# A change to a kernel

A Trainium2 kernel in raw Bass. Each change is traced through the code before it is run; then its result is given, and at the end why.

## The inputs

From the reference program:

~~~python
D_MODEL = 1024
BATCH = 1
SEQ = 1024
DEPTH = 2
DEC_BATCH = 8
DEC_SEQ = 8
PAST_LEN = 4096
PAGE_SIZE = 128
N_MIXERS = 2
N_ATT_LAYERS = (DEPTH + 1) // 2
N_SG_LAYERS = DEPTH // 2
HEAD_DIM = 128
N_HEADS = D_MODEL // HEAD_DIM
N_KV_HEADS = 2
GROUP = N_HEADS // N_KV_HEADS
IDX_HEADS = 4
IDX_DIM = 64
IDX_SCALE = (IDX_DIM ** -0.5) * (IDX_HEADS ** -0.5)
TOPK_MAX = 256
Q_BLOCK = 64
CHUNK = 128
SG_WIDTH = D_MODEL
SG_GROUPS = 8
SG_GROUP_DIM = SG_WIDTH // SG_GROUPS
D_FF = -(-8 * D_MODEL // (3 * 256)) * 256
ATT_SIZES = (N_HEADS * HEAD_DIM, N_KV_HEADS * HEAD_DIM, N_KV_HEADS * HEAD_DIM,
             IDX_HEADS * IDX_DIM, IDX_DIM, IDX_HEADS)
ATT_IN = sum(ATT_SIZES)
ATT_SPLITS = tuple(int(c) for c in np.cumsum(ATT_SIZES)[:-1])
EPS = 1e-6
kernel_name = "dsa_gmlp_hybrid_decode_step"
_drawn_inputs = setup_inputs
def setup_inputs(seed: int = 0) -> dict:
    key = jax.random.key(seed)
    ks = jax.random.split(key, 24)
    n_pages = PAST_LEN // PAGE_SIZE
    n_used = DEC_BATCH * n_pages
    n_pool = n_used + n_used // 4
    f32 = jnp.float32
    def nrm(k, shape, scale=1.0):
        return jax.random.normal(k, shape, f32) * scale
    perm = jax.random.permutation(ks[0], n_pool)
    page_table = perm[:n_used].reshape(DEC_BATCH, n_pages).astype(jnp.int32)
    return {
        "x_prompt": nrm(ks[1], (BATCH, SEQ, D_MODEL)),
        "x_sample": nrm(ks[2], (DEC_BATCH, DEC_SEQ, D_MODEL)),
        "cache_k": nrm(ks[3], (N_ATT_LAYERS, n_pool, PAGE_SIZE, N_KV_HEADS, HEAD_DIM)),
        "cache_v": nrm(ks[4], (N_ATT_LAYERS, n_pool, PAGE_SIZE, N_KV_HEADS, HEAD_DIM)),
        "cache_kidx": nrm(ks[5], (N_ATT_LAYERS, n_pool, PAGE_SIZE, IDX_DIM)),
        "page_table": page_table,
        "norm_mix": 1.0 + nrm(ks[6], (DEPTH, D_MODEL), 0.02),
        "norm_ffn": 1.0 + nrm(ks[7], (DEPTH, D_MODEL), 0.02),
        "att_w_in": nrm(ks[8], (N_ATT_LAYERS, D_MODEL, ATT_IN), D_MODEL ** -0.5),
        "att_q_norm": 1.0 + nrm(ks[9], (N_ATT_LAYERS, HEAD_DIM), 0.02),
        "att_k_norm": 1.0 + nrm(ks[10], (N_ATT_LAYERS, HEAD_DIM), 0.02),
        "att_w_out": nrm(ks[11], (N_ATT_LAYERS, N_HEADS * HEAD_DIM, D_MODEL), (N_HEADS * HEAD_DIM) ** -0.5),
        "sg_w_in": nrm(ks[12], (N_SG_LAYERS, D_MODEL, 2 * SG_WIDTH), D_MODEL ** -0.5),
        "sg_v_norm": 1.0 + nrm(ks[13], (N_SG_LAYERS, SG_WIDTH), 0.02),
        "sg_w_s": nrm(ks[14], (N_SG_LAYERS, SG_GROUPS, CHUNK, CHUNK), CHUNK ** -0.5),
        "sg_b_s": 1.0 + nrm(ks[15], (N_SG_LAYERS, SG_GROUPS, CHUNK), 0.1),
        "sg_w_out": nrm(ks[16], (N_SG_LAYERS, SG_WIDTH, D_MODEL), SG_WIDTH ** -0.5),
        "ffn_w_gu": nrm(ks[17], (DEPTH, D_MODEL, 2 * D_FF), D_MODEL ** -0.5),
        "ffn_w_down": nrm(ks[18], (DEPTH, D_FF, D_MODEL), D_FF ** -0.5),
    }
def setup_inputs(seed=0):
    import zlib
    import numpy as np
    out = dict(_drawn_inputs(seed))
    spreads = {}
    factors = {'norm_ffn': 2.799, 'att_q_norm': 8.0, 'sg_v_norm': 7.514, 'sg_b_s': 3.913}
    for name, (base, spread) in spreads.items():
        noise = np.random.default_rng([zlib.crc32(name.encode()), seed]).standard_normal(out[name].shape)
        drawn = base * np.exp(spread * noise) if base else spread * noise
        out[name] = __import__('jax').numpy.asarray(drawn.astype(out[name].dtype))
    for name, factor in factors.items():
        out[name] = (out[name] * factor).astype(out[name].dtype)
    return out
~~~

## The kernel

This version passes the check below. Parts that the changes do not touch are left out, as marked.

~~~python
from contextlib import ExitStack
import numpy as np
import concourse.bass as bass
from concourse import mybir
F32 = mybir.dt.float32
F32R = mybir.dt.float32r
BF16 = mybir.dt.bfloat16
I32 = mybir.dt.int32
ALU = mybir.AluOpType
ACT = mybir.ActivationFunctionType
AX = mybir.AxisListType
P = 128
D = 1024
KT = D // P
SEQ = 1024
NB, NQ = 8, 8
NS = NB * NQ
TOK = SEQ + NS
PAST, PAGE = 4096, 128
PAGES = PAST // PAGE
POOL = NB * PAGES + NB * PAGES // 4
HD = 128
NH, NKV = 8, 2
GR = NH // NKV
IH, ID = 4, 64
# ... lines 26 to 28 left out
EPS = 1e-6
ATT_SCALE = HD ** -0.5
IDX_SCALE = (ID ** -0.5) * (IH ** -0.5)
# ... lines 32 to 37 stand in the diff
SP_OFF = {i: sum((j + 1) * P for j in SP_TILES if j < i) for i in SP_TILES}
SP_W = sum((j + 1) * P for j in SP_TILES)
MP_OFF = {i: sum((j + 1) * P for j in range(i)) for i in range(SEQ // P)}
MP_W = sum((j + 1) * P for j in range(SEQ // P))
SS_W = PAST + NS
UNITS = 4
UK = PAST // UNITS // P
ROWS = PAGE // UK
class Scope:
    def __init__(self, nc, name):
        self.nc, self.name, self.ctx, self.sems = nc, name, ExitStack(), []
# ... lines 49 to 55 left out
    def sb(self, name, shape, dtype=F32):
        return self.ctx.enter_context(self.nc.sbuf_tensor(f"{self.name}_{name}", shape, dtype))
    def ps(self, name, shape, dtype=F32):
        return self.ctx.enter_context(self.nc.psum_tensor(f"{self.name}_{name}", shape, dtype))
    def sem(self, name):
        s = self.ctx.enter_context(self.nc.semaphore(f"{self.name}_{name}"))
        self.sems.append(s)
        return s
    def block(self):
        return self.ctx.enter_context(self.nc.Block())
def in_pairs(eng, count, step):
    for s in range(2):
        step(s, 0, s, True)
    if count > 2:
# ... lines 70 to 102 stand in the diff
        for k in range(2, KT):
# ... lines 104 to 117 stand in the diff
            nc.vector.tensor_tensor(self.lo[:, k, :], self.scaled[k % 2], self.hi[:, k, :].bitcast(F32),
                                    ALU.subtract).then_inc(self.lo_ready, 1)
        for k in range(KT):
# ... lines 121 to 127 stand in the diff
class Weights:
    def __init__(self, S):
        self.raw, self.hi, self.lo = S.sb("w_raw", [P, 2, D]), S.sb("w_hi", [P, 2, D], F32R), S.sb("w_lo", [P, 2, D], F32R)
        self.loaded = [S.sem("w_loaded0"), S.sem("w_loaded1")]
# ... lines 132 to 152 stand in the diff
        @block.sync
        def _(sp):
            if norm:
                sp.dma_start(gain[:, :], norm[1].rearrange("(k p) -> p k", p=P)).then_inc(gain_loaded, 16)
            def load(n, r, s, first, tile=weight_tile):
                if not first:
                    sp.wait_ge(W.lo_ready, n - 1)
                tile(sp, n, W.raw[:, s, :].rearrange("p (k c) -> p k c", k=KT), W.loaded[s])
# ... lines 161 to 167 left out
        def _(act):
            def split(n, r, s, first):
                act.wait_ge(W.loaded[s], 16 * r + 16)
                if not first:
                    act.wait_ge(products, NC3 * (n - 1))
                nc.scalar.activation(W.hi[:, s, :], W.raw[:, s, :], ACT.Copy).then_inc(W.hi_ready, 1)
            def drain(n, r, s):
                if evacuate == "add":
                    return
                for c, (a, w) in enumerate(CHUNKS):
                    act.wait_ge(products, NC3 * n + c + 1)
# ... lines 179 to 195 left out
        def _(dve):
            def split(n, r, s):
                dve.wait_ge(W.hi_ready, n + 1)
                nc.vector.tensor_tensor(W.lo[:, s, :], W.raw[:, s, :], W.hi[:, s, :].bitcast(F32),
                                        ALU.subtract).then_inc(W.lo_ready, 1)
            def drain(n, r, s):
                if evacuate != "add":
                    return
                for c, (a, w) in enumerate(CHUNKS):
                    dve.wait_ge(products, NC3 * n + c + 1)
                    nc.vector.tensor_tensor(dest[:, n, a:a + w], banks[NC3 * s + c][:, 0:w],
                                            dest[:, n, a:a + w], ALU.add).then_inc(evacuated, 1)
            split(0, 0, 0)
            if norm:
                dve.wait_ge(gain_loaded, 16)
                N.vector(nc, dve)
            if source is not None:
                for k in range(KT):
                    dve.wait_ge(src_hi, k + 1)
                    nc.vector.tensor_tensor(lo[:, k, :], source[:, k, :], hi[:, k, :].bitcast(F32),
                                            ALU.subtract).then_inc(x_ready, 1)
            split(1, 0, 1)
            drain(0, 0, 0)
            with dve.Fori(1, count // 2) as r:
# ... lines 220 to 222 left out
                drain(2 * r, r, 0)
            drain(count - 1, count // 2 - 1, 1)
        @block.tensor
# ... lines 226 to 236 stand in the diff
                    for k in range(KT):
                        for j, (part, m) in enumerate(W.parts(s)):
                            last = nc.tensor.matmul(banks[NC3 * s + c][:, 0:w], part[:, k * P:(k + 1) * P],
                                                    x_parts[m][:, k, a:a + w],
                                                    start=(k == 0 and j == 0), stop=(k == KT - 1 and j == 2))
                    last.then_inc(products, 1)
            in_pairs(pe, count, step)
def ffn_stage(nc, name, xT, x_parts, gain_dram, w_gu, w_down, g):
    R = FT // 2
    hi, lo = x_parts
    gu = w_gu.rearrange("(k p) (n c) -> n p k c", p=P, c=P)
    dn = w_down.rearrange("(r t p) (h n) -> r h p t n", t=2, p=P, h=2)
# ... lines 249 to 260 stand in the diff
        chunks_before = lambda r: 12 + 36 * (r - 1)
        tiles_before = lambda r: 4 + 6 * (r - 1)
        drained_before = lambda r: 6 + 30 * (r - 1)
# ... lines 264 to 266 left out
        def _(sp):
            sp.dma_start(gain[:, :], gain_dram.rearrange("(k p) -> p k", p=P)).then_inc(gain_loaded, 16)
            def load(n, s, src, wait, k=KT):
                if wait:
                    sp.wait_ge(W.lo_ready, n - 1)
                sp.dma_start(W.raw[:, s, :].rearrange("p (k c) -> p k c", k=k), src).then_inc(W.loaded[s], 16)
# ... lines 273 to 326 left out
        def _(dve):
# ... lines 328 to 354 left out
            dve.wait_ge(gain_loaded, 16)
# ... lines 356 to 375 left out
            with dve.Fori(2, R) as r:
                rnd(r)
            split(tiles_before(R) + 1, 1)
            down(R, 0, chunks_before(R))
            down(R, 1, chunks_before(R))
# ... lines 381 to 388 stand in the diff
                    free(3 * j + c)
                    for k in range(KT):
                        for q, (part, m) in enumerate(W.parts(j)):
                            last = nc.tensor.matmul(banks[3 * j + c][:, 0:w], part[:, k * P:(k + 1) * P],
                                                    x_parts[m][:, k, a:a + w],
                                                    start=(k == 0 and q == 0), stop=(k == KT - 1 and q == 2))
                    last.then_inc(products, 1)
            def down(n, h, free):
                pe.wait_ge(W.lo_ready, n + 1)
                for e in range(12):
                    o, (a, w) = e // 3, CHUNKS[e % 3]
                    free(12 * h + e)
                    for t in range(2):
                        for q, (part, m) in enumerate(W.parts(h)):
                            last = nc.tensor.matmul(banks[e % 6][:, 0:w], part[:, t * 512 + o * P:t * 512 + (o + 1) * P],
# ... lines 404 to 411 stand in the diff
                n, d = tiles_before(r), drained_before(r)
                for j in range(2):
                    wide(n + j, j, lambda e: pe.wait_ge(drained, d - 6 + e + 1))
# ... lines 415 to 418 left out
                for j in range(2):
                    wide(n + 4 + j, j, lambda e: pe.wait_ge(drained, d + 18 + e + 1))
# ... lines 421 to 423 left out
def load_stage(nc, x_prompt, x_sample, xT, g):
    TILES = SEQ // P
    with Scope(nc, "load") as S:
# ... lines 427 to 429 left out
        zeroed, consts, turned, copied = S.sem("zeroed"), S.sem("consts"), S.sem("turned"), S.sem("copied")
# ... lines 431 to 434 left out
        def _(sp):
            def load(n, r, s, first):
                if not first:
# ... lines 438 to 440 left out
            sp.wait_ge(turned, 2 * (TILES - 1))
            sp.dma_start(x_nat[0:NS, 0, :], xs).then_inc(loaded[0], 16)
# ... lines 443 to 452 stand in the diff
        @block.tensor
        def _(pe):
            pe.wait_ge(consts, 2)
            def step(n, r, s, first, rows=P):
                pe.wait_ge(loaded[s], 16 * r + 16)
                for h in range(2):
                    if not first:
                        pe.wait_ge(copied, 2 * (n - 2) + h + 1)
                    for q in range(4):
                        k = 4 * h + q
                        last = nc.tensor.transpose(tr[2 * s + h][:, q * P:q * P + rows],
                                                   x_nat[0:rows, s, k * P:(k + 1) * P], g["ident"][0:rows, 0:rows])
                    last.then_inc(turned, 1)
# ... lines 466 to 468 left out
        def _(dve):
            def step(n, r, s, first, rows=P):
                for h in range(2):
                    dve.wait_ge(turned, 2 * n + h + 1)
                    nc.vector.tensor_copy(xT[:, 4 * h:4 * h + 4, n * P:n * P + rows] if isinstance(n, int)
                                          else xT[:, 4 * h:4 * h + 4, bass.ds(n * P, rows)],
                                          tr[2 * s + h][:, :].rearrange("p (q t) -> p q t", q=4)[:, :, 0:rows]
                                          ).then_inc(copied, 1)
            in_pairs(dve, TILES, step)
            step(TILES, TILES // 2, 0, False, NS)
def store_stage(nc, xT, y_prompt, y_sample, g):
# ... lines 480 to 482 left out
    with Scope(nc, "store") as S:
# ... lines 484 to 487 left out
        rows = lambda n: P if n < TILES - 1 else NS
        block = S.block()
        @block.tensor
        def _(pe):
            for n in range(TILES):
                for h in range(2):
                    if n >= 2:
                        pe.wait_ge(copied, 2 * (n - 2) + h + 1)
                    for q in range(4):
                        last = nc.tensor.transpose(tr[2 * (n % 2) + h][0:rows(n), q * P:(q + 1) * P],
                                                   xT[:, 4 * h + q, n * P:n * P + rows(n)], g["ident"][:, :])
                    last.then_inc(turned, 1)
# ... lines 500 to 512 left out
                sp.dma_start(yp[n] if n < TILES - 1 else ys, y_nat[0:rows(n), n % 2, :]).then_inc(stored[n % 2], 16)
            for s in range(2):
                sp.wait_ge(stored[s], 16 * ((TILES + 1 - s) // 2))
# ... lines 516 to 523 stand in the diff
        def _(sp):
            sp.dma_start(gain[:, :], gain_dram.rearrange("(k p) -> p k", p=P)).then_inc(gain_loaded, 16)
        @block.scalar
        def _(act):
            N.scalar(nc, act)
# ... lines 529 to 532 left out
        def _(dve):
            dve.wait_ge(gain_loaded, 16)
            N.vector(nc, dve)
def mix_stage(nc, uv, x_parts, w_s, b_s, sgv_out, g):
    hi, lo = x_parts
    TILES = SEQ // P
    steps = [(t, h) for t in range(TILES + 1) for h in range(2)]
    with Scope(nc, "mix") as S:
        ws_nat, wsT = S.sb("ws_nat", [P, KT, P]), S.sb("wsT", [P, KT, P])
        ws_small = S.sb("ws_small", [NS, KT, NS])
        bias, bias_small = S.sb("bias", [1, KT, P]), S.sb("bias_small", [1, KT, NB, NQ])
# ... lines 544 to 549 left out
        gated, hi_ready, lo_ready, stored = S.sem("gated"), S.sem("hi_ready"), S.sem("lo_ready"), S.sem("stored")
        rows = lambda t: P if t < TILES else NS
# ... lines 552 to 578 left out
        def _(pe):
            pe.wait_ge(ws_loaded, 16 * (2 + NB))
            for h in range(2):
                for q in range(4):
                    last = nc.tensor.transpose(mx[h][:, q * P:(q + 1) * P], ws_nat[:, 4 * h + q, :], g["ident"][:, :])
                last.then_inc(ws_turned, 1)
            def turn(i):
# ... lines 586 to 588 left out
                for q in range(4):
                    last = nc.tensor.transpose(tr[i % 2][0:rows(t), q * P:(q + 1) * P],
                                               uv[:, KT + 4 * h + q, t * P:t * P + rows(t)], g["ident"][:, :])
                last.then_inc(turned, 1)
            def mix(i):
# ... lines 594 to 598 left out
                for q in range(4):
# ... lines 600 to 604 left out
                    last = nc.tensor.matmul(out, g["ones"][0:1, :], row, start=False, stop=True)
# ... lines 606 to 614 left out
        def _(act):
# ... lines 616 to 621 left out
            def high(i):
# ... lines 623 to 625 left out
                nc.scalar.activation(hi[sl], uv[sl], ACT.Copy).then_inc(hi_ready, 1)
# ... lines 627 to 632 left out
        def _(dve):
# ... lines 634 to 637 left out
            def low(i):
# ... lines 639 to 641 left out
                nc.vector.tensor_tensor(lo[sl], uv[sl], hi[sl].bitcast(F32), ALU.subtract).then_inc(lo_ready, 1)
            for i, (t, h) in enumerate(steps):
                sl = (slice(None), slice(4 * h, 4 * h + 4), slice(t * P, t * P + rows(t)))
                dve.wait_ge(mixed, i + 1)
                nc.vector.tensor_tensor(uv[sl], mx[i % 2][:, :].rearrange("p (q t) -> p q t", q=4)[:, :, 0:rows(t)],
                                        uv[sl], ALU.mult).then_inc(gated, 1)
                if i:
                    low(i - 1)
            low(len(steps) - 1)
def head_norm_stage(nc, proj, q_gain, k_gain, g):
# ... lines 652 to 709 stand in the diff
    with Scope(nc, "rows") as S:
        k_nat, ki_nat = S.sb("k_nat", [P, 2, NKV * HD]), S.sb("ki_nat", [P, 2, ID])
        kv_tr, i_tr = [S.ps(f"kv{i}", [P, 512]) for i in range(2)], [S.ps(f"i{i}", [P, 512]) for i in range(2)]
        turned, copied = S.sem("turned"), S.sem("copied")
        stored = [S.sem("stored0"), S.sem("stored1")]
        rows = lambda n: P if n < TILES - 1 else NS
        block = S.block()
        @block.tensor
        def _(pe):
            for n in range(TILES):
# ... lines 720 to 723 left out
                    nc.tensor.transpose(kv_tr[n % 2][0:r, q * P:(q + 1) * P], proj[:, KTILE + q, sl], g["ident"][:, :])
                nc.tensor.transpose(i_tr[n % 2][0:r, 0:ID], proj[0:ID, KITILE, sl], g["ident"][0:ID, 0:ID])
                nc.tensor.transpose(i_tr[n % 2][0:r, ID:ID + IH], proj[0:IH, WITILE, sl],
                                    g["ident"][0:IH, 0:IH]).then_inc(turned, 1)
# ... lines 728 to 750 left out
def score_stage(nc, proj, wi_nat, cache_kidx, page_table, unit_row, Sp, Ss, g):
# ... lines 752 to 759 left out
    NT = PAST // P
    with Scope(nc, "score") as S:
# ... lines 762 to 773 left out
        part = [S.ps(f"part{i}", [P, 512]) for i in range(2)]
        wb = S.ps("wb", [P, 512])
        pt_loaded, rows_ready = S.sem("pt_loaded"), S.sem("rows_ready")
        iota_ready, idx_ready = S.sem("iota_ready"), S.sem("idx_ready")
        kx_loaded = [S.sem("kx_loaded0"), S.sem("kx_loaded1")]
        products, relu_ready, summed = S.sem("products"), S.sem("relu_ready"), S.sem("summed")
# ... lines 780 to 829 left out
            nc.tensor.matmul(wb[:, 0:NS * IH], g["ones"][0:IH, :], w_row[:, :, :, :].rearrange("p b q h -> p (b q h)"),
                             start=True, stop=True).then_inc(wb_ready, 1)
# ... lines 832 to 936 left out
        chain, counted, zeroed, sel_ready, masks = (S.sem(n) for n in ("chain", "counted", "zeroed", "sel_ready", "masks"))
# ... lines 938 to 998 left out
def prompt_attention_stage(nc, proj, v_nat, mp, g):
    steps = [(i, h) for i in range(SEQ // P) for h in range(NH)]
    n_steps = len(steps)
    width = lambda s: (steps[s][0] + 1) * P
# ... lines 1003 to 1007 left out
    with Scope(nc, "patt") as S:
        prob, probT = S.sb("prob", [P, 2, SEQ]), S.sb("probT", [P, 2, SEQ])
        top, ntop, total, rtotal = (S.sb(n, [P, 2]) for n in ("top", "ntop", "total", "rtotal"))
# ... lines 1011 to 1018 left out
        def _(pe):
            def scores(s):
# ... lines 1021 to 1023 left out
                for a in range(0, width(s), 512):
# ... lines 1025 to 1027 left out
                    last = nc.tensor.matmul(sc[s % 2][:, a:a + w], g["identb"][:, :], mp[:, MP_OFF[i] + a:MP_OFF[i] + a + w],
# ... lines 1029 to 1031 left out
            for s, (i, h) in enumerate(steps):
# ... lines 1033 to 1035 left out
                for j, (s2, a, n) in enumerate(groups):
# ... lines 1037 to 1040 left out
                    for t in range(n):
                        last = nc.tensor.transpose(tr[j % 2][:, t * P:(t + 1) * P], prob[:, s % 2, (a + t) * P:(a + t + 1) * P],
                                                   g["ident"][:, :])
                    last.then_inc(turned, 1)
# ... lines 1045 to 1048 left out
                for t in range(i + 1):
                    last = nc.tensor.matmul(out[s % 2][:, 0:P], v_nat[:, t, kv * HD:(kv + 1) * HD],
                                            probT[:, s % 2, t * P:(t + 1) * P], start=(t == 0), stop=(t == i))
                last.then_inc(pv_ready, 1)
        @block.vector
        def _(dve):
            def tops(s):
                e = s % 2
                dve.wait_ge(scored, s + 1)
                nc.vector.reduce_max(top[:, e:e + 1], sc[e][:, 0:width(s)], AX.X).then_inc(top_ready, 1)
# ... lines 1059 to 1065 stand in the diff
                if s + 1 < n_steps:
                    tops(s + 1)
                dve.wait_ge(exp_ready, s + 1)
                nc.vector.reciprocal(rtotal[:, e:e + 1], total[:, e:e + 1]).then_inc(rtotal_ready, 1)
                dve.wait_ge(rtotal_ready, s + 1)
                nc.vector.tensor_scalar(prob[:, e, 0:width(s)], prob[:, e, 0:width(s)], rtotal[:, e:e + 1], None,
                                        ALU.mult).then_inc(prob_ready, 1)
                if s >= 1:
                    j, hh = steps[s - 1]
                    dve.wait_ge(pv_ready, s)
                    nc.vector.tensor_copy(proj[:, QT + hh, j * P:(j + 1) * P], out[(s - 1) % 2][:, 0:P]).then_inc(out_ready, 1)
            j, hh = steps[-1]
            dve.wait_ge(pv_ready, n_steps)
            nc.vector.tensor_copy(proj[:, QT + hh, j * P:(j + 1) * P], out[(n_steps - 1) % 2][:, 0:P]).then_inc(out_ready, 1)
        @block.scalar
        def _(act):
            def exps(s):
                e = s % 2
                act.wait_ge(ntop_ready, s + 1)
                if s >= 2:
# ... lines 1086 to 1092 stand in the diff
                    exps(s + 1)
                for j, (s2, a, n) in enumerate(groups):
                    if s2 != s:
# ... lines 1096 to 1100 left out
def sample_attention_stage(nc, proj, v_nat, ms, unit_row, cache_k, cache_v, g):
# ... lines 1102 to 1104 left out
    NT = PAST // P + 1
# ... lines 1106 to 1108 left out
    with Scope(nc, "satt") as S:
        qs = S.sb("qs", [P, NB, NKV, GR, NQ])
        spread = S.sb("spread", [NS, NB, NH, NQ], BF16)
        K, V = S.sb("K", [P, 2, UW]), S.sb("V", [P, 2, UW])
        KT_ = S.sb("KT", [P, 2, 512])
        prob, probT = S.sb("prob", [P, PAST + NS]), S.sb("probT", [P, NT, P])
        o_rows = S.sb("o_rows", [P, P])
        top, ntop, total, rtotal = (S.sb(n, [P, 1]) for n in ("top", "ntop", "total", "rtotal"))
# ... lines 1117 to 1152 left out
        def _(pe):
# ... lines 1154 to 1164 left out
                    last = nc.tensor.transpose(tr[n % 2][:, q * P:(q + 1) * P], K[:, i % 2, at:at + HD], g["ident"][:, :])
# ... lines 1166 to 1176 left out
            def scores(b):
# ... lines 1178 to 1180 left out
                for n in range(QPB * b, QPB * (b + 1)):
# ... lines 1182 to 1189 left out
                    last = score(half, b, kv, KT_[:, n % 2, :], 512, use)
# ... lines 1191 to 1194 left out
                for kv in range(NKV):
                    last = score(half, b, kv, proj[:, KTILE + kv, SEQ:TOK], NS, use)
                last.then_inc(scored, 1)
            for pr in range(PAIRS):
# ... lines 1199 to 1203 left out
                for j in range(PG):
# ... lines 1205 to 1208 left out
                    for q in range(4 * j, min(4 * j + 4, NT)):
                        w = P if q < NT - 1 else NS
                        last = nc.tensor.transpose(tr[j % 2][0:w, (q % 4) * P:(q % 4 + 1) * P], prob[:, q * P:q * P + w],
# ... lines 1212 to 1216 left out
                for e in range(2 * UNITS):
# ... lines 1218 to 1220 left out
                    for kv in range(NKV):
                        r = 64 * half + 32 * kv
                        for t in range(UK):
                            last = nc.tensor.matmul(out[r:r + 32, 0:HD], probT[:, c * UK + t, r:r + 32],
                                                    V[:, i % 2, (t * NKV + kv) * HD:(t * NKV + kv + 1) * HD],
                                                    start=(c == 0 and t == 0), stop=False)
                    last.then_inc(v_used, 1)
                    if c == UNITS - 1:
                        for kv in range(NKV):
                            r = 64 * half + 32 * kv
                            last = nc.tensor.matmul(out[r:r + 32, 0:HD], probT[0:NS, NT - 1, r:r + 32],
                                                    v_nat[0:NS, SEQ // P, kv * HD:(kv + 1) * HD], start=False, stop=True)
                last.then_inc(pv_ready, 1)
                pe.wait_ge(o_ready, pr + 1)
                if pr:
                    pe.wait_ge(done, 2 * pr)
                nc.tensor.transpose(o_tr[:, 0:P], o_rows[:, :], g["ident"][:, :]).then_inc(o_turned, 1)
        @block.scalar
        def _(act):
            for h in range(NH):
                nc.scalar.activation(qs[:, :, h // GR, h % GR, :],
                                     proj[:, QT + h, SEQ:TOK].rearrange("p (b q) -> p b q", b=NB), ACT.Copy).then_inc(q_ready, 1)
            for pr in range(PAIRS):
                for n in range(2 * QPB * pr, 2 * QPB * (pr + 1)):
                    act.wait_ge(turned, n + 1)
                    b, c, t, kv = quarters[n]
                    if n >= 2:
                        b2, c2, t2, _ = quarters[n - 2]
# ... lines 1249 to 1255 stand in the diff
                    if pr:
                        act.wait_ge(pv_ready, pr)
                    lo, hi = 4 * j, min(4 * j + 4, NT)
                    rows = P if hi < NT else NS
                    nc.scalar.activation(probT[0:rows, lo:hi, :], tr[j % 2][0:rows, 0:(hi - lo) * P].rearrange(
                        "p (t r) -> p t r", r=P), ACT.Copy).then_inc(probT_ready, 1)
        @block.vector
        def _(dve):
            for pr in range(PAIRS):
                for b in (2 * pr, 2 * pr + 1):
                    half = b % 2
                    for u in range(SB):
# ... lines 1268 to 1271 left out
                        w = 512 if u < SB - 1 else NS
                        nc.vector.tensor_copy(prob[64 * half:64 * half + 64, u * 512:u * 512 + w],
                                              sc[use % 2][64 * half:64 * half + 64, 0:w]).then_inc(sc_copied, 1)
# ... lines 1275 to 1281 stand in the diff
                nc.vector.tensor_scalar(prob[:, :], prob[:, :], rtotal[:, 0:1], None, ALU.mult).then_inc(prob_ready, 1)
                dve.wait_ge(pv_ready, pr + 1)
                if pr:
                    dve.wait_ge(o_turned, pr)
                nc.vector.tensor_copy(o_rows[:, :], out[:, 0:HD]).then_inc(o_ready, 1)
                dve.wait_ge(o_turned, pr + 1)
                for half in range(2):
                    b = 2 * pr + half
                    nc.vector.tensor_copy(proj[:, QT:QT + NH, SEQ + NQ * b:SEQ + NQ * (b + 1)],
# ... lines 1291 to 1298 stand in the diff
            return S.sb("x_hi", [P, KT, TOK], F32R), S.sb("x_lo", [P, KT, TOK], F32R)
        def tiles_of(w):
            v = w.rearrange("(k p) (n c) -> n p k c", p=P, c=P)
            return lambda eng, n, dst, sem: eng.dma_start(dst, v[n]).then_inc(sem, 16)
        load_stage(nc, a["x_prompt"], a["x_sample"], xT, g)
        with Scope(nc, "att") as A:
            proj = A.sb("proj", [P, NPROJ, TOK])
# ... lines 1306 to 1308 left out
            def last_tiles(eng, n, dst, sem):
                w = w_in.rearrange("(k p) n -> p k n", p=P)
                if n == KITILE:
                    eng.dma_start(dst[:, :, 0:ID], w[:, :, n_full:n_full + ID]).then_inc(half_loaded, 16)
                    eng.wait_ge(half_loaded, 16)
                    eng.dma_start(dst[:, :, ID:2 * ID], w[:, :, n_full:n_full + ID]).then_inc(sem, 16)
                else:
# ... lines 1316 to 1322 stand in the diff
            flat = lambda n: o[n].rearrange("a b t h d -> (a b t) (h d)") if n[0] in "kv" and "idx" not in n else \
                o[n].rearrange("a b t d -> (a b t) d")
            rows_stage(nc, proj, v_nat, wi_nat, [[flat(n + s) for n in ("k", "v", "kidx")] for s in ("_prompt", "_sample")], g)
            with Scope(nc, "masks") as M:
# ... lines 1327 to 1331 left out
                prompt_attention_stage(nc, proj, v_nat, mp, g)
                sample_attention_stage(nc, proj, v_nat, ms, unit_row, a["cache_k"][0], a["cache_v"][0], g)
            with Scope(nc, "attoutx") as X:
                linear_stage(nc, "attout", parts(X), tiles_of(a["att_w_out"][0]), KT, "add", xT, g, source=proj)
        with Scope(nc, "ffn0x") as X:
            ffn_stage(nc, "ffn0", xT, parts(X), a["norm_ffn"][0], a["ffn_w_gu"][0], a["ffn_w_down"][0], g)
        with Scope(nc, "sg") as G:
# ... lines 1339 to 1345 stand in the diff
                mix_stage(nc, uv, pr, a["sg_w_s"][0], a["sg_b_s"][0], o["sgv_sample"].rearrange("a b q d -> (a b q) d"), g)
                linear_stage(nc, "sgout", pr, tiles_of(a["sg_w_out"][0]), KT, "add", xT, g)
        with Scope(nc, "ffn1x") as X:
            ffn_stage(nc, "ffn1", xT, parts(X), a["norm_ffn"][1], a["ffn_w_gu"][1], a["ffn_w_down"][1], g)
        store_stage(nc, xT, o["y_prompt"], o["y_sample"], g)
INS = ("x_prompt", "x_sample", "cache_k", "cache_v", "cache_kidx", "page_table", "norm_mix", "norm_ffn", "att_w_in",
# ... lines 1352 to 1369 left out
~~~

## The check

Each version is built for the chip and then run in the instruction-level simulator with its race detector on. The run must end, and the outputs must be finite and agree with the reference within bounds. A version can fail by a data race, a semaphore race, a deadlock, NaN or inf, wrong values, a read of memory that it has not written, or a refusal by the build. The simulator fills memory that was never written with NaN and refuses most reads of bytes that still belong to an earlier tile.

## Change 1, to the kernel above

~~~diff
--- before.py
+++ after.py
@@ -32,6 +32,7 @@
 LOWEST = -3.0e38
 CHUNKS = ((0, 364), (364, 364), (728, 360))
 NC3 = len(CHUNKS)
+NTT = SEQ // P + 1
 QT, KTILE, VTILE, QITILE, KITILE, WITILE = 0, 8, 10, 12, 14, 15
 NPROJ = 16
 SP_TILES = tuple(range(TOPK // P, SEQ // P))
@@ -70,33 +71,64 @@
         with eng.Fori(1, count // 2) as r:
             for s in range(2):
                 step(2 * r + s, r, s, False)
+class Rstd:
+    def __init__(self, S, sums, columns, width):
+        self.sums, self.width = sums, width
+        self.mean, self.root, self.y, self.a, self.r = (S.sb(n, [P, columns]) for n in
+                                                        ("mean", "root", "rinv", "newton", "rstd"))
+        self.root_ready, self.link = S.sem("root_ready"), S.sem("rstd_link")
+        self.READY = 6
+    def scalar(self, nc, act):
+        act.wait_ge(self.link, 1)
+        nc.scalar.activation(self.root[:, :], self.mean[:, :], ACT.Sqrt).then_inc(self.root_ready, 1)
+    def vector(self, nc, dve):
+        nc.vector.tensor_scalar(self.mean[:, :], self.sums, 1.0 / self.width, EPS, ALU.mult, ALU.add).then_inc(self.link, 1)
+        dve.wait_ge(self.root_ready, 1)
+        nc.vector.reciprocal(self.y[:, :], self.root[:, :]).then_inc(self.link, 1)
+        dve.wait_ge(self.link, 2)
+        nc.vector.tensor_tensor(self.a[:, :], self.y[:, :], self.y[:, :], ALU.mult).then_inc(self.link, 1)
+        dve.wait_ge(self.link, 3)
+        nc.vector.tensor_tensor(self.a[:, :], self.a[:, :], self.mean[:, :], ALU.mult).then_inc(self.link, 1)
+        dve.wait_ge(self.link, 4)
+        nc.vector.tensor_scalar(self.a[:, :], self.a[:, :], -0.5, 1.5, ALU.mult, ALU.add).then_inc(self.link, 1)
+        dve.wait_ge(self.link, 5)
+        nc.vector.tensor_tensor(self.r[:, :], self.a[:, :], self.y[:, :], ALU.mult).then_inc(self.link, 1)
+def column_sums(nc, out, squares, ones):
+    for t in range(NTT):
+        a = min(t * P, TOK - P)
+        last = nc.tensor.matmul(out[:, t:t + 1], squares[:, a:a + P], ones[:, 0:1], start=True, stop=True)
+    return last
+def spread_rows(nc, out, columns, ident):
+    for t in range(NTT):
+        skip = t * P - min(t * P, TOK - P)
+        last = nc.tensor.matmul(out[:, t * P:(t + 1) * P - skip], columns[:, t:t + 1].to_broadcast([P, P]),
+                                ident[:, skip:P], start=True, stop=True)
+    return last
 class Norm:
-    def __init__(self, S, x, gain, width, ones, eps, tmp, hi=None, lo=None):
-        self.x, self.gain, self.width, self.ones, self.eps = x, gain, width, ones, eps
-        self.sq = [tmp[:, 0, :], tmp[:, 1, :]]
-        self.acc, self.root, self.scaled = tmp[:, 2, :], tmp[:, 3, :], [tmp[:, 4, :], tmp[:, 5, :]]
+    def __init__(self, S, x, gain, width, g, tmp, rows, hi=None, lo=None):
+        self.x, self.gain, self.g, self.rows = x, gain, g, rows
+        self.sq, self.acc, self.scaled = [tmp[:, 0, :], tmp[:, 1, :]], tmp[:, 2, :], [tmp[:, 3, :], tmp[:, 4, :]]
         self.hi, self.lo = hi, lo
+        self.sums = S.ps("sums", [P, 512])
+        self.rstd = Rstd(S, self.sums[:, 0:NTT], NTT, width)
         self.sq_ready, self.sq_added, self.sum_ready = S.sem("sq_ready"), S.sem("sq_added"), S.sem("sum_ready")
-        self.root_ready, self.rinv_ready = S.sem("root_ready"), S.sem("rinv_ready")
+        self.rows_ready = S.sem("rows_ready")
         self.scaled_ready, self.hi_ready, self.lo_ready = S.sem("scaled_ready"), S.sem("hi_ready"), S.sem("lo_ready")
     def scalar(self, nc, act):
         for k in range(KT):
             if k >= 2:
                 act.wait_ge(self.sq_added, max(1, k - 2))
             nc.scalar.activation(self.sq[k % 2], self.x(k), ACT.Square).then_inc(self.sq_ready, 1)
-        for c, (a, w) in enumerate(CHUNKS):
-            act.wait_ge(self.sum_ready, c + 1)
-            nc.scalar.activation(self.root[:, a:a + w], self.banks[c][:, 0:w], ACT.Sqrt,
-                                 bias=self.eps[:, 0:1], scale=1.0 / self.width).then_inc(self.root_ready, 1)
+        self.rstd.scalar(nc, act)
         if self.hi is not None:
             for k in range(KT):
                 act.wait_ge(self.scaled_ready, k + 1)
                 nc.scalar.activation(self.hi[:, k, :], self.scaled[k % 2], ACT.Copy).then_inc(self.hi_ready, 1)
     def tensor(self, nc, pe):
         pe.wait_ge(self.sq_added, KT - 1)
-        for c, (a, w) in enumerate(CHUNKS):
-            nc.tensor.matmul(self.banks[c][:, 0:w], self.ones[:, :], self.acc[:, a:a + w],
-                             start=True, stop=True).then_inc(self.sum_ready, 1)
+        column_sums(nc, self.sums, self.acc, self.g["ones"]).then_inc(self.sum_ready, 1)
+        pe.wait_ge(self.rstd.link, self.rstd.READY)
+        spread_rows(nc, self.rows, self.rstd.r, self.g["ident"]).then_inc(self.rows_ready, 1)
     def vector(self, nc, dve):
         dve.wait_ge(self.sq_ready, 2)
         nc.vector.tensor_tensor(self.acc, self.sq[0], self.sq[1], ALU.add).then_inc(self.sq_added, 1)
@@ -104,14 +136,13 @@
             dve.wait_ge(self.sq_ready, k + 1)
             dve.wait_ge(self.sq_added, k - 1)
             nc.vector.tensor_tensor(self.acc, self.acc, self.sq[k % 2], ALU.add).then_inc(self.sq_added, 1)
-        for c, (a, w) in enumerate(CHUNKS):
-            dve.wait_ge(self.root_ready, c + 1)
-            nc.vector.reciprocal(self.root[:, a:a + w], self.root[:, a:a + w]).then_inc(self.rinv_ready, 1)
-        dve.wait_ge(self.rinv_ready, NC3)
+        dve.wait_ge(self.sum_ready, 1)
+        self.rstd.vector(nc, dve)
+        dve.wait_ge(self.rows_ready, 1)
         if self.hi is None:
             for k in range(KT):
                 nc.vector.scalar_tensor_tensor(out=self.x(k), in0=self.x(k), scalar=self.gain[:, k:k + 1],
-                                               in1=self.root, op0=ALU.mult, op1=ALU.mult).then_inc(self.scaled_ready, 1)
+                                               in1=self.rows[:, 0:TOK], op0=ALU.mult, op1=ALU.mult).then_inc(self.scaled_ready, 1)
             return
         def low(k):
             dve.wait_ge(self.hi_ready, k + 1)
@@ -121,7 +152,7 @@
             if k >= 2:
                 dve.wait_ge(self.lo_ready, k - 1)
             nc.vector.scalar_tensor_tensor(out=self.scaled[k % 2], in0=self.x(k), scalar=self.gain[:, k:k + 1],
-                                           in1=self.root, op0=ALU.mult, op1=ALU.mult).then_inc(self.scaled_ready, 1)
+                                           in1=self.rows[:, 0:TOK], op0=ALU.mult, op1=ALU.mult).then_inc(self.scaled_ready, 1)
             if k >= 1:
                 low(k - 1)
         low(KT - 1)
@@ -132,21 +163,29 @@
         self.hi_ready, self.lo_ready = S.sem("w_hi_ready"), S.sem("w_lo_ready")
     def parts(self, s):
         return ((self.hi[:, s, :], 0), (self.hi[:, s, :], 1), (self.lo[:, s, :], 0))
+def first_tile(nc, pe, W, banks, x_parts, x_ready, products):
+    for k in range(KT):
+        pe.wait_ge(x_ready, k + 1)
+        for c, (a, w) in enumerate(CHUNKS):
+            for j, (part, m) in enumerate(W.parts(0)):
+                last = nc.tensor.matmul(banks[c][:, 0:w], part[:, k * P:(k + 1) * P], x_parts[m][:, k, a:a + w],
+                                        start=(k == 0 and j == 0), stop=(k == KT - 1 and j == 2))
+            if k == KT - 1:
+                last.then_inc(products, 1)
 def linear_stage(nc, name, x_parts, weight_tile, count, evacuate, dest, g, norm=None, load_last=None, source=None, tmp=None):
     with Scope(nc, name) as S:
         W = Weights(S)
         hi, lo = x_parts
-        banks = [S.ps(f"acc{i}", [P, 512]) for i in range(2 * NC3)]
+        acc = S.ps("acc", [P, 2 * NC3 * 512])
+        banks = [acc[:, 512 * i:512 * (i + 1)] for i in range(2 * NC3)]
         products, evacuated = S.sem("products"), S.sem("evacuated")
         gain_loaded = S.sem("gain_loaded")
         if norm:
             gain = S.sb("gain", [P, KT])
-            tmp = S.sb("norm_tmp", [P, 6, TOK]) if tmp is None else tmp
-            N = Norm(S, norm[0], gain, D, g["ones"], g["eps"], tmp, hi, lo)
-            N.banks = banks
-            x_ready, x_count = N.lo_ready, KT
+            N = Norm(S, norm[0], gain, D, g, tmp, acc[:, NC3 * 512:], hi, lo)
+            x_ready = N.lo_ready
         elif source is not None:
-            src_hi, x_ready, x_count = S.sem("src_hi"), S.sem("src_lo"), KT
+            src_hi, x_ready = S.sem("src_hi"), S.sem("src_lo")
         else:
             x_ready = None
         block = S.block()
@@ -226,11 +265,11 @@
         def _(pe):
             if norm:
                 N.tensor(nc, pe)
-                pe.wait_ge(N.root_ready, NC3)
-            if x_ready is not None:
-                pe.wait_ge(x_ready, x_count)
             def step(n, r, s, first):
                 pe.wait_ge(W.lo_ready, n + 1)
+                if isinstance(n, int) and n == 0 and x_ready is not None:
+                    first_tile(nc, pe, W, banks, x_parts, x_ready, products)
+                    return
                 for c, (a, w) in enumerate(CHUNKS):
                     if not first:
                         pe.wait_ge(evacuated, NC3 * (n - 2) + c + 1)
@@ -249,12 +288,12 @@
     with Scope(nc, name) as S:
         W = Weights(S)
         gain = S.sb("gain", [P, KT])
-        tmp = S.sb("norm_tmp", [P, 6, TOK])
+        tmp = S.sb("norm_tmp", [P, 5, TOK])
         a_hi, a_lo = S.sb("act_hi", [P, 2, TOK], F32R), S.sb("act_lo", [P, 2, TOK], F32R)
         gated = tmp[:, 0:2, :]
-        banks = [S.ps(f"acc{i}", [P, 512]) for i in range(6)]
-        N = Norm(S, lambda k: xT[:, k, :], gain, D, g["ones"], g["eps"], tmp, hi, lo)
-        N.banks = banks
+        acc = S.ps("acc", [P, 6 * 512])
+        banks = [acc[:, 512 * i:512 * (i + 1)] for i in range(6)]
+        N = Norm(S, lambda k: xT[:, k, :], gain, D, g, tmp, acc[:, NC3 * 512:], hi, lo)
         gain_loaded, products = S.sem("gain_loaded"), S.sem("products")
         silu_ready, drained = S.sem("silu_ready"), S.sem("drained")
         act_hi_ready, act_lo_ready = S.sem("act_hi_ready"), S.sem("act_lo_ready")
@@ -381,8 +420,6 @@
         @block.tensor
         def _(pe):
             N.tensor(nc, pe)
-            pe.wait_ge(N.root_ready, NC3)
-            pe.wait_ge(N.lo_ready, KT)
             def wide(n, j, free):
                 pe.wait_ge(W.lo_ready, n + 1)
                 for c, (a, w) in enumerate(CHUNKS):
@@ -404,8 +441,9 @@
                                                     (a_hi, a_lo)[m][:, t, a:a + w],
                                                     start=(t == 0 and q == 0), stop=(t == 1 and q == 2))
                     last.then_inc(products, 1)
-            for j in range(2):
-                wide(j, j, lambda e: None)
+            pe.wait_ge(W.lo_ready, 1)
+            first_tile(nc, pe, W, banks, x_parts, N.lo_ready, products)
+            wide(1, 1, lambda e: None)
             for j in range(2):
                 wide(2 + j, j, lambda e: pe.wait_ge(silu_ready, e + 1))
             with pe.Fori(1, R) as r:
@@ -443,10 +481,9 @@
         @block.gpsimd
         def _(pool):
             nc.gpsimd.memset(g["ones"][:, :], 1.0).then_inc(zeroed, 1)
-            nc.gpsimd.memset(g["eps"][:, :], EPS).then_inc(zeroed, 1)
             nc.gpsimd.memset(g["ident"][:, :], 0.0).then_inc(zeroed, 1)
             nc.gpsimd.memset(g["identb"][:, :], 0.0).then_inc(zeroed, 1)
-            pool.wait_ge(zeroed, 4)
+            pool.wait_ge(zeroed, 3)
             for m in (g["ident"], g["identb"]):
                 nc.gpsimd.affine_select(out=m[:, :], in_=m[:, :], compare_op=ALU.not_equal, fill=1.0, base=0,
                                         pattern=[[-1, P]], channel_multiplier=1).then_inc(consts, 1)
@@ -516,8 +553,7 @@
 def norm_stage(nc, x, gain_dram, g):
     with Scope(nc, "vnorm") as S:
         gain = S.sb("gain", [P, KT])
-        N = Norm(S, x, gain, D, g["ones"], g["eps"], S.sb("tmp", [P, 6, TOK]))
-        N.banks = [S.ps(f"sum{i}", [P, 512]) for i in range(NC3)]
+        N = Norm(S, x, gain, D, g, S.sb("tmp", [P, 5, TOK]), S.ps("rows", [P, NC3 * 512]))
         gain_loaded = S.sem("gain_loaded")
         block = S.block()
         @block.sync
@@ -652,58 +688,46 @@
     HEADS = NH + NKV
     with Scope(nc, "hnorm") as S:
         gain = S.sb("gain", [P, 2])
-        sq, root = S.sb("sq", [P, NC3, 364]), S.sb("root", [P, NC3, 364])
-        sums = [S.ps(f"sum{i}", [P, 512]) for i in range(NC3)]
-        gain_loaded, sq_ready, sum_ready = S.sem("gain_loaded"), S.sem("sq_ready"), S.sem("sum_ready")
-        root_ready, rinv_ready, done = S.sem("root_ready"), S.sem("rinv_ready"), S.sem("done")
+        sq = S.sb("sq", [P, 2, TOK])
+        rows = [S.ps(f"rows{i}", [P, NC3 * 512]) for i in range(2)]
+        sums = S.ps("sums", [P, 512])
+        rstd = Rstd(S, sums[:, 0:HEADS * NTT], HEADS * NTT, HD)
+        gain_loaded, gain_ready, sq_ready, sum_ready = S.sem("gain_loaded"), S.sem("gain_ready"), S.sem("sq_ready"), S.sem("sum_ready")
+        rows_ready, done = S.sem("rows_ready"), S.sem("done")
         block = S.block()
         @block.sync
         def _(sp):
             sp.dma_start(gain[:, 0:1], q_gain.unsqueeze(1)).then_inc(gain_loaded, 16)
             sp.dma_start(gain[:, 1:2], k_gain.unsqueeze(1)).then_inc(gain_loaded, 16)
-        def heads(eng, step):
-            step(0, True, 0)
-            with eng.Fori(1, NH) as t:
-                step(t, False, 0)
-            for t in range(NH, HEADS):
-                step(t, False, 1)
         @block.scalar
         def _(act):
-            def step(t, first, which):
-                for c, (a, w) in enumerate(CHUNKS):
-                    if not first:
-                        act.wait_ge(sum_ready, NC3 * (t - 1) + c + 1)
-                    nc.scalar.activation(sq[:, c, 0:w], proj[:, t, a:a + w], ACT.Square).then_inc(sq_ready, 1)
-                for c, (a, w) in enumerate(CHUNKS):
-                    act.wait_ge(sum_ready, NC3 * t + c + 1)
-                    if not first:
-                        act.wait_ge(done, NC3 * (t - 1) + c + 1)
-                    nc.scalar.activation(root[:, c, 0:w], sums[c][:, 0:w], ACT.Sqrt, bias=g["eps"][:, 0:1],
-                                         scale=1.0 / HD).then_inc(root_ready, 1)
-            heads(act, step)
+            for t in range(HEADS):
+                if t >= 2:
+                    act.wait_ge(sum_ready, t - 1)
+                nc.scalar.activation(sq[:, t % 2, :], proj[:, t, :], ACT.Square).then_inc(sq_ready, 1)
+            rstd.scalar(nc, act)
         @block.tensor
         def _(pe):
-            def step(t, first, which):
-                for c, (a, w) in enumerate(CHUNKS):
-                    pe.wait_ge(sq_ready, NC3 * t + c + 1)
-                    if not first:
-                        pe.wait_ge(root_ready, NC3 * (t - 1) + c + 1)
-                    nc.tensor.matmul(sums[c][:, 0:w], g["ones"][:, :], sq[:, c, 0:w], start=True,
-                                     stop=True).then_inc(sum_ready, 1)
-            heads(pe, step)
+            for t in range(HEADS):
+                pe.wait_ge(sq_ready, t + 1)
+                column_sums(nc, sums[:, t * NTT:(t + 1) * NTT], sq[:, t % 2, :], g["ones"]).then_inc(sum_ready, 1)
+            pe.wait_ge(rstd.link, rstd.READY)
+            for t in range(HEADS):
+                if t >= 2:
+                    pe.wait_ge(done, t - 1)
+                spread_rows(nc, rows[t % 2], rstd.r[:, t * NTT:(t + 1) * NTT], g["ident"]).then_inc(rows_ready, 1)
         @block.vector
         def _(dve):
             dve.wait_ge(gain_loaded, 32)
-            def step(t, first, which):
-                for c, (a, w) in enumerate(CHUNKS):
-                    dve.wait_ge(root_ready, NC3 * t + c + 1)
-                    nc.vector.reciprocal(root[:, c, 0:w], root[:, c, 0:w]).then_inc(rinv_ready, 1)
-                for c, (a, w) in enumerate(CHUNKS):
-                    dve.wait_ge(rinv_ready, NC3 * t + c + 1)
-                    nc.vector.scalar_tensor_tensor(out=proj[:, t, a:a + w], in0=proj[:, t, a:a + w],
-                                                   scalar=gain[:, which:which + 1], in1=root[:, c, 0:w],
-                                                   op0=ALU.mult, op1=ALU.mult).then_inc(done, 1)
-            heads(dve, step)
+            nc.vector.tensor_scalar(gain[:, 0:1], gain[:, 0:1], ATT_SCALE, None, ALU.mult).then_inc(gain_ready, 1)
+            dve.wait_ge(sum_ready, HEADS)
+            rstd.vector(nc, dve)
+            dve.wait_ge(gain_ready, 1)
+            for t in range(HEADS):
+                which = 0 if t < NH else 1
+                dve.wait_ge(rows_ready, t + 1)
+                nc.vector.scalar_tensor_tensor(out=proj[:, t, :], in0=proj[:, t, :], scalar=gain[:, which:which + 1],
+                                               in1=rows[t % 2][:, 0:TOK], op0=ALU.mult, op1=ALU.mult).then_inc(done, 1)
 def rows_stage(nc, proj, v_nat, wi_nat, outs, g):
     (k_p, v_p, i_p), (k_s, v_s, i_s) = outs
     TILES = SEQ // P + 1
@@ -1059,7 +1083,7 @@
                 dve.wait_ge(top_ready, s + 1)
                 if s >= 2:
                     dve.wait_ge(exp_ready, s - 1)
-                nc.vector.tensor_scalar(ntop[:, e:e + 1], top[:, e:e + 1], -ATT_SCALE, None, ALU.mult).then_inc(ntop_ready, 1)
+                nc.vector.tensor_scalar(ntop[:, e:e + 1], top[:, e:e + 1], -1.0, None, ALU.mult).then_inc(ntop_ready, 1)
             tops(0)
             for s, (i, h) in enumerate(steps):
                 e = s % 2
@@ -1086,7 +1110,7 @@
                     act.wait_ge(turned, last_group[s - 2] + 1)
                     act.wait_ge(rtotal_ready, s - 1)
                 nc.scalar.activation(prob[:, e, 0:width(s)], sc[e][:, 0:width(s)], ACT.Exp, bias=ntop[:, e:e + 1],
-                                     scale=ATT_SCALE, accum_out=total[:, e:e + 1]).then_inc(exp_ready, 1)
+                                     scale=1.0, accum_out=total[:, e:e + 1]).then_inc(exp_ready, 1)
             exps(0)
             for s in range(n_steps):
                 if s + 1 < n_steps:
@@ -1249,7 +1273,7 @@
                         act.wait_ge(scored, SB * b2 + 2 * c2 + t2 + 1)
                     nc.scalar.activation(KT_[:, n % 2, :], tr[n % 2][:, :], ACT.Copy).then_inc(KT_ready, 1)
                 act.wait_ge(ntop_ready, pr + 1)
-                nc.scalar.activation(prob[:, :], prob[:, :], ACT.Exp, bias=ntop[:, 0:1], scale=ATT_SCALE,
+                nc.scalar.activation(prob[:, :], prob[:, :], ACT.Exp, bias=ntop[:, 0:1], scale=1.0,
                                      accum_out=total[:, 0:1]).then_inc(exp_ready, 1)
                 for j in range(PG):
                     act.wait_ge(p_turned, PG * pr + j + 1)
@@ -1275,7 +1299,7 @@
                 dve.wait_ge(sc_copied, 2 * SB * (pr + 1))
                 nc.vector.reduce_max(top[:, :], prob[:, :], AX.X).then_inc(top_ready, 1)
                 dve.wait_ge(top_ready, pr + 1)
-                nc.vector.tensor_scalar(ntop[:, :], top[:, :], -ATT_SCALE, None, ALU.mult).then_inc(ntop_ready, 1)
+                nc.vector.tensor_scalar(ntop[:, :], top[:, :], -1.0, None, ALU.mult).then_inc(ntop_ready, 1)
                 dve.wait_ge(exp_ready, pr + 1)
                 nc.vector.reciprocal(rtotal[:, :], total[:, :]).then_inc(rtotal_ready, 1)
                 dve.wait_ge(rtotal_ready, pr + 1)
@@ -1291,8 +1315,7 @@
                                           o_tr[:, 64 * half:64 * half + 64].rearrange("p (h q) -> p h q", h=NH)).then_inc(done, 1)
 def trunk(nc, a, o):
     with Scope(nc, "trunk") as T, nc.allow_non_contiguous_dma(reason="a few small vectors and 8 x 8 blocks"):
-        g = {"ones": T.sb("ones", [P, P]), "ident": T.sb("ident", [P, P]), "identb": T.sb("identb", [P, P], BF16),
-             "eps": T.sb("eps", [P, 1])}
+        g = {"ones": T.sb("ones", [P, P]), "ident": T.sb("ident", [P, P]), "identb": T.sb("identb", [P, P], BF16)}
         xT = T.sb("xT", [P, KT, TOK])
         x = lambda k: xT[:, k, :]
         def parts(S):
@@ -1316,7 +1339,7 @@
                     eng.dma_start(dst[:, :, 0:IH], w[:, :, n_full + ID:n_full + ID + IH]).then_inc(sem, 16)
             with Scope(nc, "attx") as X:
                 linear_stage(nc, "attin", parts(X), tiles_of(w_in[:, 0:n_full]), NPROJ, "copy", proj, g,
-                             norm=(x, a["norm_mix"][0]), load_last=last_tiles, tmp=proj[:, 0:6, :])
+                             norm=(x, a["norm_mix"][0]), load_last=last_tiles, tmp=proj[:, 0:5, :])
             head_norm_stage(nc, proj, a["att_q_norm"][0], a["att_k_norm"][0], g)
             v_nat, wi_nat = A.sb("v_nat", [P, SEQ // P + 1, NKV * HD]), A.sb("wi_nat", [P, SEQ // P + 1, IH])
             unit_row = A.sb("unit_row", [P, NB, UNITS], I32)
@@ -1339,7 +1362,7 @@
             uv = G.sb("uv", [P, 2 * KT, TOK])
             with Scope(nc, "sgx") as X:
                 linear_stage(nc, "sgin", parts(X), tiles_of(a["sg_w_in"][0]), 2 * KT, "gelu", uv, g,
-                             norm=(x, a["norm_mix"][1]), tmp=uv[:, 0:6, :])
+                             norm=(x, a["norm_mix"][1]), tmp=uv[:, 0:5, :])
             norm_stage(nc, lambda k: uv[:, KT + k, :], a["sg_v_norm"][0], g)
             with Scope(nc, "sgy") as X:
                 pr = parts(X)
~~~

### Trace

1. Hunks in order.
- `NTT = 9`.
- New `Rstd` (five `[P, columns]` SBUF tiles, semaphores `root_ready` and `rstd_link`), `column_sums` and `spread_rows`.
- `Norm`: drops `root` and the bias tile, uses five slots of `tmp`, adds PSUM `sums`, and reads `rows` from PSUM.
- `first_tile`: weight tile 0 accumulated k-outer over banks 0 to 2.
- `linear_stage` and `ffn_stage`: one six-bank `acc`, with `rows` = banks 3 to 5; the waits for the whole x are removed.
- `load_stage`: the eps memset goes, `zeroed` 4 to 3.
- `norm_stage`: `rows` (3 banks).
- `head_norm_stage`: rewritten, `ATT_SCALE` folded into the q gain.
- Both attention stages: scale 1.0 and negation by -1.0.
- `trunk`: eps removed, `tmp` six slots to five.

2. `column_sums`. TOK = 1088. At t=0, a=0; t=4, a=512; t=7, a=896; t=8, a=min(1024, 960)=960. With squares stationary (K=128, M=128) and a `ones` column moving, `out[p, t]` is the sum over partitions for token a+p. All 128 partitions are written, nothing beyond token 1087 is read. Does repeated `start=True` in one bank spoil earlier columns? The Trainium skill's PSUM page says it clears bits over the bank, not data; each column is one complete matmul, so all columns survive.

3. `spread_rows`. Stationary is column t repeated 128 times, moving is the identity, so `out[m, n] = col[skip+n]`. At t=0, skip=0 and columns 0:128 get tokens 0 to 127. At t=8, skip=1024-960=64; columns 1024:1088 get col[64..127], tokens 1024 to 1087. Does a write cross a bank? t=0..3 fill bank 0, t=4..7 bank 1, t=8 the start of bank 2: none crosses. Columns 0:1088 are all written, exactly what `rows[:, 0:TOK]` reads. The zero-step stationary view is fp32, partition from dim 0, a legal free-dimension step.

4. `Rstd` chain on `link`: mean 1, reciprocal 2, y² 3, a·mean 4, affine 5, r 6. Waits: ACT `link >= 1` before Sqrt; DVE `root_ready >= 1` before the reciprocal, 2 before y², 3 before a·mean, 4 before the affine, 5 before r. Each read has its producer's completion behind it, and only DVE increments `link`, one at a time. `READY = 6` is r's increment. Value: mean = sums/width + EPS, r = y(1.5 - 0.5·y²·mean), a Newton step toward mean^-1/2, so the old formula's value holds and EPS enters once.

5. `Norm` cross-engine. PE waits `sq_added >= 7`: one add at k=0/1 plus k=2..7 gives 7. PE then raises `sum_ready` to 1; DVE reads `sums` only after it; PE waits link 6; DVE waits `rows_ready >= 1`. ACT goes from squares to `rstd.scalar` to `hi`. Can this cycle? PE needs DVE's chain, the chain needs ACT's Sqrt, and Sqrt needs link 1, which needs only `sum_ready`. It is acyclic. One increment on the last matmul suffices because TensorE matmuls complete in program order by the skill's TensorE page.

6. `scalar_tensor_tensor` has in0 in SBUF and in1 in PSUM: one PSUM tensor input, legal on VectorE. Its read spans three banks, and the skill's advanced page says one instruction may read several.

7. Does PE collide with DVE's reads of `rows` (banks 3 to 5)? `first_tile` writes `banks[0..2]` while DVE still scales later k. Tile 1 uses banks 3 to 5 and has no evacuation wait, but comes behind `first_tile`'s last `pe.wait_ge(x_ready, 8)`. `lo_ready = 8` is low(7), which waits `hi_ready 8`, which needs `scaled_ready 8`: the last read of `rows` is complete. In `ffn_stage`, `wide(1, 1, ...)` stands behind the same wait. Closed.

8. `first_tile` contents. At k=0 it waits `x_ready >= 1`; `low(0)` waits for `hi_ready 1`, so both parts of slice 0 exist. k=3 waits 4, k=7 waits 8. Start falls only at k=0, j=0, and the three interleaved groups sit in separate banks. `products` rises to 1, 2, 3 in c order at k=7, as `drain(0)` expects. In `Fori`, n is not an int, so the branch is Python-time only. For attout, x_ready is `src_lo`, raised per k after `src_hi`; for sgout x_ready is None and the ordinary path runs.

9. `tmp` inside `proj` and `uv`: slots 0 to 4. Could draining tile 0 overwrite a live slot? The drain waits `products >= 1`, behind `lo_ready 8`; squares, `acc` and `scaled` are then finished. `scaled[k % 2]` is reused at k=2 after `lo_ready >= 1`, hence after hi(0) and low(0). In ffn, `gated` is slots 0 and 1; the lines writing it are left out, though tile 0's products still follow all of the normalization.

10. `head_norm_stage`. ACT t=2 waits `sum_ready >= 1`, t=9 waits 8: slot reuse is covered. PE fills 10·9 = 90 columns of one bank; DVE waits `sum_ready >= 10`. `rows[t % 2]`: t=2 waits `done >= 1`, t=9 waits 8. DVE writes `proj[:, t, :]` only after all squares, because sum_ready 10 implies sq_ready 10. Gain column 0 is loaded (32), scaled, and read after `gain_ready >= 1`. Heads 0 to 7 take column 0, heads 8 and 9 column 1; k stays unscaled.

11. Scale fold: q·k now carries `ATT_SCALE`, and exp(s - top) replaces exp(ATT_SCALE·(s - top)) in both stages. Does the mask change meaning? It was multiplied by 0.088 and now is not, so a negative mask only excludes harder; its values stand in left-out lines. Indexer projections are tiles 12 to 15, not normalized here.

12. Space. PSUM: linear and ffn 6+1 banks, vnorm 3+1, hnorm 3+3+1; all within 8. SBUF in attin: 34816 xT + 69632 proj + 69632 parts + 24576 weights is 198656, plus about 1.5 KiB, below 208 KiB; ffn shrinks by one slot. `zeroed` now has three memsets and a wait of 3. Printed lines use `eps` nowhere else.

13. Weighing: no fault is found on the printed lines. The riskiest access is tile 1 writing the banks that held `rows`; `pe.wait_ge(x_ready, k + 1)` at k=7 closes it. A pass is expected, with left-out lines as the residue.

Verdict before the run: it passes the check (chance of passing: 87 in 100).

### Result

The version passed the check.

## Why change 1 passed

A near version failed with a data race:

~~~text
PsumBankConflict: PSUM bank conflict (core 0): Activation READ(attin_sums) and the earlier DVE READ(attin_sums) both use PSUM bank 6, partitions 0-31, and nothing orders them: the earlier instruction is DVE instruction #27 and engine Activation is only synchronized with DVE instructions through #26.
[cut]
~~~

From that version to this one (the hunks that bear on the fault; 5 others are left out):

~~~diff
--- before.py
+++ after.py
@@ -73,13 +73,13 @@
                 step(2 * r + s, r, s, False)
 class Rstd:
-    def __init__(self, S, sums, columns, width, eps):
-        self.sums, self.width, self.eps = sums, width, eps
+    def __init__(self, S, sums, columns, width):
+        self.sums, self.width = sums, width
         self.mean, self.root, self.y, self.a, self.r = (S.sb(n, [P, columns]) for n in
                                                         ("mean", "root", "rinv", "newton", "rstd"))
         self.root_ready, self.link = S.sem("root_ready"), S.sem("rstd_link")
         self.READY = 6
-    def scalar(self, nc):
-        nc.scalar.activation(self.root[:, :], self.sums, ACT.Sqrt, bias=self.eps[:, 0:1],
-                             scale=1.0 / self.width).then_inc(self.root_ready, 1)
+    def scalar(self, nc, act):
+        act.wait_ge(self.link, 1)
+        nc.scalar.activation(self.root[:, :], self.mean[:, :], ACT.Sqrt).then_inc(self.root_ready, 1)
     def vector(self, nc, dve):
         nc.vector.tensor_scalar(self.mean[:, :], self.sums, 1.0 / self.width, EPS, ALU.mult, ALU.add).then_inc(self.link, 1)
@@ -120,6 +120,5 @@
                 act.wait_ge(self.sq_added, max(1, k - 2))
             nc.scalar.activation(self.sq[k % 2], self.x(k), ACT.Square).then_inc(self.sq_ready, 1)
-        act.wait_ge(self.sum_ready, 1)
-        self.rstd.scalar(nc)
+        self.rstd.scalar(nc, act)
         if self.hi is not None:
             for k in range(KT):
~~~

The place most easily broken is `Rstd`, where two engines need the sums held in one PSUM bank. In this version only DVE reads that bank: `nc.vector.tensor_scalar(self.mean[:, :], self.sums, ...)`. ACT takes its input from SBUF, `self.mean`, after `act.wait_ge(self.link, 1)`, and DVE alone raises `link`.

In the near version `scalar` read `self.sums` itself with `ACT.Sqrt`, behind only `act.wait_ge(self.sum_ready, 1)`. That wait orders ACT after the matmuls, not against DVE's `tensor_scalar`, which waits on the same count. The message names exactly this pair: `Activation READ(attin_sums)` and `DVE READ(attin_sums)`, bank 6, nothing ordering them. The rule comes from the message and from the Trainium skill's PSUM page: two engines on one bank and quadrant at once collide, two reads included.

The other new PSUM sharing, `rows` in banks 3 to 5, is kept by `pe.wait_ge(x_ready, k + 1)` in `first_tile`: at k=7 it asks for 8, so DVE's last scaling has completed before tile 1 writes those banks.

On a chip. No chip run of this version is shown, and a pass in the simulator leaves that open.

The trace in hindsight. Steps 4, 5 and 7 decided it. Step 4 has `link >= 1` before Sqrt and `root_ready >= 1` before the reciprocal, but treats them as data order only; it never says that ACT no longer touches the bank of `sums`, which is what the near version got wrong. Step 13 names the `rows` banks as the riskiest access; that closure holds, but the run that failed did so at `sums`. The recounts hold: 9 columns, skip 64, 90 columns, `link` to 6, 7 adds, 7 PSUM banks in hnorm. Steps 9 and 11 rested on left-out lines (the `gated` writes, the mask values), and the pass settles both for the simulator.

To carry over. When a change lets a second engine use a small PSUM result, check that the two engines' accesses to that bank are ordered with each other, reads included, and not only each after the producer.
